# A change to a kernel

A Trainium2 kernel in raw Bass. Each change is traced through the code before it is run; then its result is given, and at the end why.

## The inputs

From the reference program:

~~~python
D_MODEL = 1024
BATCH = 1
SEQ = 512
DEPTH = 2
DEC_BATCH = 8
DEC_SEQ = 8
PAST_LEN = 1024
PAGE_SIZE = 128
N_A_LAYERS = DEPTH // 2
N_B_LAYERS = DEPTH - N_A_LAYERS
D_FF = 2816
CONV_WIDTH = 31
CONV_INNER = D_MODEL
GROUPS = ((128, 1), (512, 4), (2048, 16))
N_GROUPS = 3
HEADS_PER_GROUP = 8
HEAD_DIM = 64
ATTN_WIDTH = HEADS_PER_GROUP * HEAD_DIM
Q_WIDTH = N_GROUPS * ATTN_WIDTH
KV_WIDTH = N_GROUPS * 2 * ATTN_WIDTH
N_BUCKETS = 32
MAX_DISTANCE = 2048
QBLOCK = 128
EPS = 1e-6
NEG_INF = -1e30
kernel_name = "yoco_conformer_dilated_attn_step"
_drawn_inputs = setup_inputs
def setup_inputs(seed: int = 0) -> dict:
    key = jax.random.key(seed)
    ks = jax.random.split(key, 24)
    def nrm(k, shape, scale):
        return jax.random.normal(k, shape, jnp.float32) * scale
    def buf(w):
        return min(w, PAST_LEN)
    kvshape = (2, HEADS_PER_GROUP, HEAD_DIM)
    return {
        "x_prompt": nrm(ks[0], (BATCH, SEQ, D_MODEL), 1.0),
        "x_sample": nrm(ks[1], (DEC_BATCH, DEC_SEQ, D_MODEL), 1.0),
        "state_conv": nrm(ks[2], (N_A_LAYERS, DEC_BATCH, CONV_WIDTH - 1, CONV_INNER), 0.5),
        "cache_kv_w128": nrm(ks[3], (DEC_BATCH, buf(GROUPS[0][0])) + kvshape, 1.0),
        "cache_kv_w512": nrm(ks[4], (DEC_BATCH, buf(GROUPS[1][0])) + kvshape, 1.0),
        "cache_kv_w2048": nrm(ks[5], (DEC_BATCH, buf(GROUPS[2][0])) + kvshape, 1.0),
        "norms": 1.0 + nrm(ks[6], (DEPTH, 3, D_MODEL), 0.02),
        "ffn_w_in": nrm(ks[7], (DEPTH, 2, D_MODEL, 2 * D_FF), D_MODEL ** -0.5),
        "ffn_w_out": nrm(ks[8], (DEPTH, 2, D_FF, D_MODEL), D_FF ** -0.5),
        "conv_w_pw1": nrm(ks[9], (N_A_LAYERS, D_MODEL, 2 * CONV_INNER), D_MODEL ** -0.5),
        "conv_b_pw1": nrm(ks[10], (N_A_LAYERS, 2 * CONV_INNER), 0.02),
        "conv_w_dw": nrm(ks[11], (N_A_LAYERS, CONV_WIDTH, CONV_INNER), CONV_WIDTH ** -0.5),
        "conv_b_dw": nrm(ks[12], (N_A_LAYERS, CONV_INNER), 0.02),
        "conv_ln_g": 1.0 + nrm(ks[13], (N_A_LAYERS, CONV_INNER), 0.02),
        "conv_ln_b": nrm(ks[14], (N_A_LAYERS, CONV_INNER), 0.02),
        "conv_w_pw2": nrm(ks[15], (N_A_LAYERS, CONV_INNER, D_MODEL), CONV_INNER ** -0.5),
        "conv_b_pw2": nrm(ks[16], (N_A_LAYERS, D_MODEL), 0.02),
        "norm_kv": 1.0 + nrm(ks[17], (D_MODEL,), 0.02),
        "w_kv": nrm(ks[18], (D_MODEL, KV_WIDTH), D_MODEL ** -0.5),
        "attn_w_q": nrm(ks[19], (N_B_LAYERS, D_MODEL, Q_WIDTH), D_MODEL ** -0.5),
        "attn_w_o": nrm(ks[20], (N_B_LAYERS, ATTN_WIDTH, D_MODEL), ATTN_WIDTH ** -0.5),
        "rel_bias": nrm(ks[21], (N_BUCKETS, N_GROUPS * HEADS_PER_GROUP), 0.5),
        "norm_final": 1.0 + nrm(ks[22], (D_MODEL,), 0.02),
    }
def setup_inputs(seed=0):
    import zlib
    import numpy as np
    out = dict(_drawn_inputs(seed))
    spreads = {}
    factors = {'conv_ln_g': 4.029,
     'conv_ln_b': 4.637,
     'conv_b_pw2': 2.859,
     'norm_kv': 8.162,
     'norm_final': 8.045}
    for name, (base, spread) in spreads.items():
        noise = np.random.default_rng([zlib.crc32(name.encode()), seed]).standard_normal(out[name].shape)
        drawn = base * np.exp(spread * noise) if base else spread * noise
        out[name] = __import__('jax').numpy.asarray(drawn.astype(out[name].dtype))
    for name, factor in factors.items():
        out[name] = (out[name] * factor).astype(out[name].dtype)
    return out
~~~

## The kernel

This version passes the check below. Parts that the changes do not touch are left out, as marked.

~~~python
import concourse.bass as bass
from concourse import mybir
import numpy as np
f32, f32r = mybir.dt.float32, mybir.dt.float32r
ALU, ACT, AX = mybir.AluOpType, mybir.ActivationFunctionType, mybir.AxisListType
P = 128
D, FF, SEQ, NB, NT = 1024, 2816, 512, 8, 8
SMP = NB * NT
TOK = SEQ + SMP
HALF = TOK // 2
KD, KF = D // P, FF // P
CW = 31
# ... lines 13 to 15 left out
HEADS, HD, AW = 8, 64, 512
# ... lines 17 to 21 left out
TT = 5
# ... lines 23 to 26 left out
R_LEN = R0_LEN + 2 * R1_LEN
# ... lines 28 to 91 left out
def bias_onehots():
    one = np.zeros((33, R_LEN), np.float32)
    def put(col, ok, dist):
        one[np.where(ok, bucket(np.where(ok, dist, 0)), 32), col] = 1.0
# ... lines 96 to 119 left out
    rows = np.zeros((NT, P), np.float32)
# ... lines 121 to 125 left out
UNITS = 3 * NB
T_BANK, O_BANK = 5, 4
def prompt_unit(i):
    return divmod(i // 3 * 2 + i % 3, 4) if i % 3 < 2 else None
def sample_unit(i):
    return i // 3 if i % 3 == 2 else None
def sample_keys_of(s):
    e, x = divmod(s + 1, 3)
    return (e, x) if e < NB else None
def prompt_keys_of(s):
    j, g = divmod(s + 3, 6)
    return (j, g) if 0 < j < PAIRS and g < 3 else None
def turn_table():
    order = [(("kp", 0, g), "act") for g in range(3)]
    for s in range(-1, UNITS + 3):
# ... lines 141 to 147 left out
            order.append((("o", sample_unit(s - 3)), "dve"))
        if 0 <= s - 2 < UNITS:
            order += [(("p", s - 2, x), "act" if x == 1 else "dve") for x in range(3)]
    count, place = dict(act=0, dve=0), {}
    for q, (what, engine) in enumerate(order):
        count[engine] += 1
# ... lines 154 to 160 stand in the diff
    def mark(self, instruction):
        instruction.then_inc(self.sem, 1)
        self.n += 1
    def wait(self, back=0):
        at = self.n - back
        self.engine.wait_ge(self.sem, at if self.i is None else self.i * self.per + at)
    def loop(self, i, per):
        self.i, self.per, self.start = i, per, self.n
# ... lines 169 to 171 left out
def trunk_program(nc, I, O):
    sb0 = (nc.sbuf_usable_end - nc.sbuf_bytes_remaining + 63) // 64 * 64
    at = [sb0]
    def place(name, shape, dt=f32):
        t = nc.alloc_sbuf_tensor_at(name, shape, dt, offset=at[0])
        at[0] += (int(np.prod(shape[1:])) * 4 + 31) // 32 * 32
        return t
    xT = place("xT", [P, KD, 2, HALF])
    hH = place("hH", [P, KD, 2, HALF], f32r)
    hL = place("hL", [P, KD, 2, HALF], f32r)
# ... lines 182 to 184 left out
    rstd = place("rstd", [P, 2, HALF])
    par = place("par", [P, KD, NPAR])
    ident = place("ident", [P, P])
    ones = place("ones", [P, P])
    ta_at = at[0]
    ta = place("ta", [P, 2, HALF])
    tb = place("tb", [P, 2, HALF])
    eps = place("eps", [P, 1])
    rstdT = place("rstdT", [P, 8])
    keep = at[0]
    at[0] = rstd_at
    hSa = place("hSa", [P, 4, P], f32r)
    at[0] = ta_at
    junk = place("junk", [P, D])
    at[0] = ta_at
    hSb = place("hSb", [P, 4, P], f32r)
    at[0] = keep
# ... lines 202 to 205 left out
        at[0] = A0
# ... lines 207 to 210 left out
    at[0] = w_at
    wst = place("wst", [P, 4, 8 * P])
    at[0] = w_at + 10 * BLK * 4
    wHL = place("wHL", [P, 2, 2, 8 * P], f32r)
    wH, wL = wHL[:, :, 0, :], wHL[:, :, 1, :]
    at[0] = w_at + 4 * BLK * 4
    hlA = place("hlA", [P, 3, 2, BLK], f32r)
    at[0] = w_at + 4 * BLK * 4
    oWA = place("oWA", [P, 2 * NU * P], f32r)
    RAW = 10
    at[0] = w_at + RAW * BLK * 4
    raws = place("raws", [P, 3, 4 * BLK])
# ... lines 223 to 228 stand in the diff
    at[0] = A0 + 12 * BLK * 4
    tE = place("tE", [P, 3, KD // 2, 2, HALF], f32r)
    C0_ = at[0]
    actH, actL = place("actH", [P, NU, 2, HALF], f32r), place("actL", [P, NU, 2, HALF], f32r)
    assert at[0] <= A_END
    at[0] = C0_ + (2 * NU - 2) * TOK * 4
    diag = place("diag", [P, TT, P])
    assert at[0] <= A_END
    at[0] = sb0 + KD * TOK * 4
    tM = place("tM", [P, 4, KD // 2, 2, HALF], f32r)
    assert at[0] <= w_at
    def terms(skip, many, some):
        at[0] = C0_ + skip
        got = place(f"hM{many}{skip}", [P, many, 4, HALF]), place(f"hW{some}{skip}", [P, some, 4, HALF])
        assert at[0] <= A_END
        return got
    at[0] = C0_
    xr, parR = place("xr", [P, TT, D]), place("parR", [NPAR, D])
# ... lines 247 to 249 left out
    stR, ucat, cT, un, wR, wQ, id32 = region(
        ("stR", [120, 2, D]), ("ucat", [P, KD, UW]), ("cT", [P, KD, 2, HALF]),
        ("un", [P, KD, SMP]), ("wR", [P, NQ, KD, NS]), ("wQ", [P, 4, KD, NS]), ("id32", [P, 32]))
    c_at = A_END // 32 * 32 - 2 * KD * TOK * 4
    assert at[0] <= c_at
    at[0] = c_at
    cH, cL = place("cH", [P, KD, 2, HALF], f32r), place("cL", [P, KD, 2, HALF], f32r)
    at[0] = c_at
    uV, dW = place("uV", [P, 2, 4, VW]), place("dW", [P, 2, 4, NS, 32])
    assert at[0] <= c_at + 2 * KD * TOK * 4
    at[0] = A0
    cst = place("cst", [SMP, 2, D])
    at[0] = A0 + 2 * D * 4
    Rsb, sbias0 = place("Rsb", [24, R_LEN]), place("sbias0", [P, SC])
    at[0] = sb0 + KD * TOK * 4
# ... lines 265 to 277 left out
    at[0] = C0_
# ... lines 279 to 282 left out
    at[0] = A0 + (12 * 4 * P + 12 * SMP + 12 * 32 + 2 * 9 * AW) * 4
# ... lines 284 to 289 left out
    at[0] = H0
# ... lines 291 to 301 left out
    kn, vn = new_rows(ta), (new_rows(tb), new_rows(rstd))
    at[0] = H0
    yg, yst = place("yg", [P, KD, 2, HALF]), place("yst", [P, TT, D])
    assert at[0] <= w_at + 4 * BLK * 4
    ps = nc.alloc_psum_tensor("ps", [P, 8, 512], f32)
    def pair(p):
        return ps[:, 2 * p:2 * p + 2, 0:HALF]
    def tile(t, k):
        return t[:, k] if isinstance(k, int) else t[:, bass.ds(k, 1)].rearrange("p o a b -> p (o a) b")
    def tokens(t, k=None):
        return (t[:] if k is None else tile(t, k)).rearrange("p a b -> p (a b)")
# ... lines 313 to 320 left out
        return kk * P + (r if kk > 3 else 0)
    rvec = nc.dram_tensor("rvec", (24, R_LEN), f32, kind="Internal").ap()
    sbd = nc.dram_tensor("sbd", (P, SC), f32, kind="Internal").ap()
    kvs = nc.dram_tensor("kvs", (TOK, 6 * AW), f32, kind="Internal").ap()
    kvs3 = kvs.rearrange("t (g x) -> (t g) x", g=3)
    names = """par_in norms_in gain_t gain_ready xa_copied xs_t x_in0 x_in1 bias_in st_in rvec_out sbd_out sbias_in kv_out0 kv_out1 kv_copy cache_copy
# ... lines 327 to 333 stand in the diff
        b_in0 b_in1 t_mm t_act t_dve s_mm sm_ready p_ready dn_ready pn_ready pv_mm o_evac kc_in0 kc_in1 kc_in2
        vc_in0 vc_in1 yg_ready yt y_low y_high y_inv dve_self act_self pool_self""".split()
    S = {n: nc.alloc_semaphore(n) for n in names}
    w_in = [nc.alloc_semaphore(f"w_in{s}") for s in range(4)]
    HB, hn = {}, 0
    for name, k in (("pw1", 8), ("pw2", 8), ("kv", 8), ("q", 8), ("wo", 8)):
        HB[name] = hn
        hn += k
    XV = dict(ffn0_in=0, ffn0=1, pw1=2, ffn1_in=3, ffn1=4, kv=5, ffn2_in=5, ffn2=6, q=7, ffn3_in=8, ffn3=9, final=10)
    SQ = dict(pw1=1, ffn1_in=2, kv=3, ffn2_in=3, q=4, ffn3_in=5, final=6)
    GAIN = dict(ffn0_in=NORM, pw1=NORM + 1, ffn1_in=NORM + 2, kv=NORM_KV, ffn2_in=NORM + 3, q=NORM + 4,
                ffn3_in=NORM + 5, final=NORM_F)
    AFTER = ("pw1", "kv", "q", "final")
    ROUND = dict(ffn0_in=1, pw1=2, ffn1_in=3, ffn2_in=4, q=5, ffn3_in=6)
# ... lines 348 to 354 left out
    def parts(what, n, g, u, x):
        r = slot_row(n, g, u)
        if what[0] == "A":
            a, b = {"A1": (0, 1), "A2": (1, 3), "A3": (0, 3)}[what]
# ... lines 359 to 392 left out
    def _(sp):
        xp = I["x_prompt"][0].rearrange("(k p) n -> p k n", p=P)
        xs = I["x_sample"].rearrange("b t n -> (b t) n")
        def x_half(h):
            cols = slice(h * (D // 2), (h + 1) * (D // 2))
            sp.dma_start(xr[:, 0:4, cols], xp[:, :, cols]).then_inc(S[f"x_in{h}"], 16)
            sp.dma_start(xr[0:SMP, 4, cols], xs[:, cols]).then_inc(S[f"x_in{h}"], 16)
# ... lines 400 to 435 left out
        def after_units(n, ph):
            sp.wait_ge(S["f_ready"], split_no(n, 1, "SB", NU - 1))
# ... lines 438 to 548 left out
        for c in range(4, 12):
# ... lines 550 to 552 left out
            elif c < 8:
                if c == 7:
                    sp.wait_ge(S["std_ready"], ROUND["q"])
# ... lines 556 to 588 left out
        sp.wait_ge(S["sm_ready"], UNITS)
        stream("wo")
        sp.wait_ge(S["pv_mm"], UNITS)
# ... lines 592 to 596 left out
        for t in range(TT):
# ... lines 598 to 601 left out
            else:
                sp.dma_start(O["y_sample"].rearrange("b t n -> (b t) n"), yst[0:SMP, t, :]).then_inc(S["y_out"], 16)
        sp.wait_ge(S["y_out"], 16 * TT)
    @block.gpsimd
    def _(pool):
# ... lines 607 to 609 left out
        nc.gpsimd.affine_select(out=ident[:], in_=ident[:], compare_op=ALU.not_equal, fill=1.0, base=0,
                                pattern=[[-1, P]], channel_multiplier=1).then_inc(S["ident_ready"], 1)
        def squares(ph):
            n = SQ[ph] - 1
            for k in range(1, KD - (ph == "final")):
                pool.wait_ge(S["sq_in"], KD * n + k + 1)
                if k > 1:
                    pool.wait_ge(S["sq_added"], (KD - 2) * n + k - 1)
                nc.gpsimd.tensor_tensor(tokens(tb), tokens(tb), tokens(ta), ALU.add
                                        ).then_inc(S["sq_added" if k < KD - 1 else "sq_ready"], 1)
# ... lines 620 to 685 left out
        squares("ffn1_in")
        shift_cache(2, range(4, 8), "ffn1", 14, 35)
        squares("kv")
        for n in range(6):
# ... lines 690 to 693 left out
            pool.dma_start(kvs[SEQ:TOK, cols], kvst[0:SMP, n % 2, 4, :]).then_inc(out, 16)
        pool.wait_ge(S["kv_out0"], 16 * 6)
        pool.wait_ge(S["kv_out1"], 16 * 6)
        for g in range(3):
# ... lines 698 to 701 left out
            pool.dma_start(O[f"kv{g}_sample"][:, CACHE[g] - NT:].rearrange("b t v h d -> b t (v h d)"),
                           kvs[SEQ:TOK, cols].rearrange("(b t) n -> b t n", t=NT)).then_inc(S["kv_copy"], 16)
        shift_cache(1, ph="ffn2", start=7, every=17)
        squares("q")
        for i in range(UNITS):
            if prompt_unit(i):
                t, n = probabilities(i)
                pool.wait_ge(S["dn_ready"], i + 1)
# ... lines 710 to 716 stand in the diff
        me = Steps(act, S["act_self"])
        def split_high(c, s, size):
            if size is None:
                return
            if isinstance(c, int) and c < 2:
# ... lines 722 to 725 left out
            nc.scalar.copy(wH[:, s % 2, 0:size], wst[:, s, 0:size]).then_inc(S["w_h"], 1)
        def gain_high(ph, k):
            act.wait_ge(S["x_ready"], KD * XV[ph] + k + 1)
            g = column(k, GAIN[ph])
            if ph == "final":
                nc.scalar.mul(tokens(yg, k), tokens(xT, k), g).then_inc(S["yg_ready"], 1)
            else:
                nc.scalar.mul(tokens(hH, k), tokens(xT, k), g).then_inc(S["h_h"], 1)
        def square(ph, k):
            n = SQ[ph] - 1
            act.wait_ge(S["x_ready"], KD * XV[ph] + k + 1)
            if k > 1:
                act.wait_ge(S["sq_added"], (KD - 2) * n + k - 1)
            nc.scalar.activation(ta[:] if k else tb[:], xT[:, k], ACT.Square).then_inc(S["sq_in"], 1)
        def std(ph):
            act.wait_ge(S["ss_done"], SUMS[ph])
            nc.scalar.activation(rstd[:], pair(1), ACT.Sqrt, scale=1.0 / D, bias=eps[:, 0:1]
                                 ).then_inc(S["std_ready"], 1)
        def roots(n):
            if n == 0:
                me.wait()
                nc.scalar.activation(rstdT[:, 0:TT], rstdT[:, 0:TT], ACT.Sqrt, scale=1.0 / D, bias=eps[:, 0:1]
# ... lines 748 to 754 stand in the diff
                act.wait_ge(S["inv_done"], ROOT[n])
            act.wait_ge(S["t_ready"], term_no(n, KD // 2 - 1, 3))
            for t in range(4):
                nc.scalar.mul(diag[:, t], ident[:], rstdT[:, t:t + 1])
            nc.scalar.mul(diag[0:SMP, 4, 0:SMP], ident[0:SMP, 0:SMP], rstdT[0:SMP, 4:5]).then_inc(S["diag_ready"], 1)
        def scales_out(n, sample):
            act.wait_ge(S["bc_mm"], 2 * n + sample + 1)
            if sample:
                nc.scalar.copy(tokens(rstd)[:, SEQ:TOK], ps[:, 4, 0:SMP]).then_inc(S["std_ready"], 1)
            else:
                nc.scalar.copy(tokens(rstd)[:, 0:SEQ], ps[:, 4, :]).then_inc(S["bc_out"], 1)
        def std_tokens(ph):
            act.wait_ge(S["ssT_done"], ROUNDT[ph])
            nc.scalar.activation(rstdT[:, 0:TT], ps[:, 6, 0:TT], ACT.Sqrt, scale=1.0 / D, bias=eps[:, 0:1]
                                 ).then_inc(S["stdT_ready"], 1)
        def term_high(n, p, k):
            hM, hW = TERMS[n]
            m, w = p % hM.shape[1], p % hW.shape[1]
            ph = f"ffn{n}_in"
            act.wait_ge(S["x_ready"], KD * XV[ph] + 2 * p + k + 1)
            if k == 0 and p >= hW.shape[1]:
                act.wait_ge(S["t_ready"], term_no(n, p - hW.shape[1], 2))
            if k == 1 and p >= hM.shape[1]:
                act.wait_ge(S["t_ready"], term_no(n, p - hM.shape[1], 3))
            o = hW[:, w, 0:4:3] if k == 0 else hM[:, m, 0:3:2]
            nc.scalar.mul(o, xT[:, 2 * p + k], column(2 * p + k, GAIN[ph])).then_inc(S["t_x"], 1)
        def term_split_high(n, p, x):
            act.wait_ge(S["t_sum"], 3 * (KD // 2) * n + 3 * p + x)
            o, a = term_parts(n, p, x, 0)
            nc.scalar.copy(o, a).then_inc(S["t_h"], 1)
        def unit_high(n, g, what, u):
# ... lines 786 to 794 left out
            else:
                act.wait_ge(S["sums"], 3 * (unit_no(n, g, u) - 1) + (2 if what == "SA" else 3))
            o, a = parts(what, n, g, u, 0)
            nc.scalar.copy(o, a).then_inc(S["f_h"], 1)
        def out_high(n, g, m):
# ... lines 800 to 810 left out
            nc.scalar.copy(o, a).then_inc(S["f_h"], 1)
        def units_start(n, g, kinds=None):
            for what in kinds or KINDS[g]:
                unit_high(n, g, what, 0)
        def units(n, g):
            def silu(u):
                act.wait_ge(S["silu_in"], unit_no(n, g, u))
                nc.scalar.activation(ta[:], ta[:], ACT.Silu).then_inc(S["silu_done"], 1)
            def act_high(u):
                act.wait_ge(S["act_in"], unit_no(n, g, u))
                nc.scalar.copy(actH[:, u], tb[:]).then_inc(S["act_h"], 1)
            for u in range(NU):
# ... lines 823 to 832 left out
                nc.scalar.copy(cs[:, 0], ps[:, P_BANK["P1"], 0:HALF]).then_inc(S["p1_copied"], 1)
# ... lines 834 to 877 left out
        for row, name in ((B_DW, "conv_b_dw"), (LN_G, "conv_ln_g"), (LN_B, "conv_ln_b"), (B_PW2, "conv_b_pw2")):
# ... lines 879 to 893 left out
        def x_tile(k):
            act.wait_ge(S["x_t"], k + 1)
            nc.scalar.copy(tokens(xT, k)[:, 0:SEQ], ps[:, X_BANK[k], :]).then_inc(S["xa_copied"], 1)
# ... lines 897 to 918 left out
        def conv_out(n):
# ... lines 920 to 922 left out
            nc.scalar.activation(o[:, SEQ:TOK], ps[:, 1, 0:SMP], ACT.Identity, bias=b).then_inc(S["cp_ready"], 1)
        for ct in range(KD):
# ... lines 925 to 928 left out
            nc.scalar.activation(tb[:], tb[:], ACT.Sigmoid, bias=column(ct, B_PW1 + 1)).then_inc(S["glu_done"], 1)
            if ct > CD:
                conv_out(ct - 1 - CD)
        for n in range(4):
            rows = 30 if n < 2 else SMP
# ... lines 934 to 937 left out
        for k in range(KD):
# ... lines 939 to 941 left out
            nc.scalar.activation((ta, tb)[k % 2][:], cT[:, k], ACT.Square).then_inc(S["csq_ready"], 1)
# ... lines 943 to 949 left out
        for k in range(KD):
            act.wait_ge(S["ln_in"], k + 1)
            me.mark(nc.scalar.activation(cT[:, k], cT[:, k], ACT.Silu, scale=par[:, k:k + 1, LN_G],
                                         bias=par[:, k:k + 1, LN_B]))
            me.wait()
            nc.scalar.copy(cH[:, k], cT[:, k]).then_inc(S["h_h"], 1)
# ... lines 956 to 983 left out
        act.wait_ge(S["sq_ready"], SQ["kv"])
        for x in range(2):
            for src, c in ((hH, 0), (hL, SMP)):
                nx = nc.scalar.copy(hS[x][:, :, c:c + SMP], src[:, 4 * x:4 * x + 4, 1, HALF - SMP:HALF].bitcast(f32))
            nx.then_inc(S["hs_ready"], 1)
        for n in range(6):
            for s in range(4):
# ... lines 991 to 996 left out
                if s == 3:
# ... lines 998 to 1001 left out
                    nc.scalar.mul(kvst[0:SMP, n % 2, 4, :], ps[SMP:P, 4, :], rstdT[SMP:P, 4:5]).then_inc(S["kv_low"], 1)
# ... lines 1003 to 1021 left out
        def keys_sample(e, x, j):
# ... lines 1023 to 1025 left out
            nc.scalar.copy(kTs[:, j, a:a + n], turned(("ks", e, x, j))[:, 0:n]).then_inc(S["t_act"], 1)
# ... lines 1027 to 1039 left out
        for s in range(-1, UNITS + 3):
            if 0 <= s - 1 < UNITS:
# ... lines 1042 to 1049 left out
            if 0 <= s - 2 < UNITS:
                q, _, _ = TURN["p", s - 2, 1]
                act.wait_ge(S["t_mm"], q + 1)
                nc.scalar.copy(pT[:, 4:8, :].rearrange("p x n -> p (x n)"), turned(("p", s - 2, 1))
                               ).then_inc(S["t_act"], 1)
        act.wait_ge(S["pv_mm"], UNITS - 1)
        split_high(CB["wo"], 0, SIZE["wo"])
        act.wait_ge(S["o_evac"], UNITS - 1)
        for k in range(PAIRS):
            nc.scalar.copy(oH[:, k, 0], oT[:, k, 0]).then_inc(S["h_h"], 1)
        act.wait_ge(S["t_dve"], TURN["o", NB - 1][2])
        act.wait_ge(S["o_evac"], UNITS)
# ... lines 1062 to 1083 stand in the diff
            r = P if t < 4 else SMP
            if t == 0:
                act.wait_ge(S["y_inv"], 1)
            act.wait_ge(S["yt"], t + 1)
            nc.scalar.mul(yst[0:r, t, D // 2:D], ps[0:r, 2 * (t % 4) + 1, :], rstdT[0:r, t:t + 1]
                          ).then_inc(S["y_high"], 1)
    @block.vector
    def _(dve):
# ... lines 1092 to 1098 left out
        def gain_low(ph, k):
# ... lines 1100 to 1102 left out
            nc.vector.scalar_tensor_tensor(tile(hL, k), tile(xT, k), column(k, GAIN[ph]), tile(hH, k).bitcast(f32),
# ... lines 1104 to 1108 left out
        def invert_std(ph):
            dve.wait_ge(S["std_ready"], ROUND[ph])
            me.mark(nc.vector.reciprocal(rstd[:], rstd[:]))
            me.wait()
        def residual(ph, m, chunk, p, scale):
# ... lines 1114 to 1122 left out
            nx.then_inc(S["x_ready"], 1)
# ... lines 1124 to 1152 left out
        def sums_1_3(n, g, u):
            slot, count = LOAD[n, g, u]
            if u:
                dve.wait_ge(S["f_ready"], split_no(n, g, "SB", u - 1))
            elif g:
                dve.wait_ge(S["f_ready"], split_no(n, 0, "SB", NU - 1))
# ... lines 1159 to 1177 left out
        def units_start(n, g, kinds=None):
            for what in kinds or KINDS[g]:
                unit_low(n, g, what, 0)
        def units(n, g):
            B = P_BANK
            def sums_of_first(u):
# ... lines 1184 to 1186 left out
                nc.vector.tensor_tensor(cs[:, 1:3], ps[:, B["P6"]:B["P2"] + 1, 0:HALF],
                                        cs[:, 0:1].broadcast_to([P, 2, HALF]), ALU.add).then_inc(S["c11_out"], 1)
            def sums_of_second(u):
# ... lines 1190 to 1192 left out
                nc.vector.tensor_tensor(cs[:, 4:6], ps[:, B["P7"]:B["P5"] + 1, 0:HALF],
                                        cs[:, 1:2].broadcast_to([P, 2, HALF]), ALU.add).then_inc(S["u34_out"], 1)
            def up_sums(u):
                dve.wait_ge(S["f_mm"], product_no(n, g, "P4", u))
                dve.wait_ge(S["u34_out"], unit_no(n, g, u))
                nc.vector.tensor_tensor(tb[:, ::-1], ps[:, B["P5"]:B["P4"] + 1, 0:HALF],
                                        cs[:, 4:5].broadcast_to([P, 2, HALF]), ALU.add).then_inc(S["c22_out"], 1)
# ... lines 1200 to 1205 left out
            def gate_scale(u):
                dve.wait_ge(S["c12_out"], unit_no(n, g, u))
                if u == 0 and g == 0:
                    dve.wait_ge(S["std_ready"], ROUND[f"ffn{n}_in"])
                nc.vector.tensor_tensor(ta[:], cs[:, 2:4], rstd[:], ALU.mult).then_inc(S["silu_in"], 1)
            def gated(u):
                dve.wait_ge(S["c22_out"], unit_no(n, g, u))
                dve.wait_ge(S["silu_done"], unit_no(n, g, u))
                nc.vector.tensor_tensor(tb[:], ta[:], tb[:], ALU.mult).then_inc(S["act_in"], 1)
            def act_low(u):
                dve.wait_ge(S["act_h"], unit_no(n, g, u))
                nc.vector.tensor_tensor(actL[:, u], tb[:], actH[:, u].bitcast(f32), ALU.subtract
                                        ).then_inc(S["act_ready"], 1)
            for u in range(NU):
# ... lines 1220 to 1229 left out
                elif g == 0:
                    if n in ROOT:
                        dve.wait_ge(S["root_done"], ROOT[n])
                        nc.vector.reciprocal(rstdT[:, 0:TT], rstdT[:, 0:TT]).then_inc(S["inv_done"], 1)
# ... lines 1234 to 1269 left out
        def outputs(n, g):
            for m in range(KD):
# ... lines 1272 to 1277 left out
                if m >= 2:
                    dve.wait_ge(S["x_ready"], KD * XV[f"ffn{n}" if g == 0 else AFTER[n]] + m - 1)
# ... lines 1280 to 1285 left out
                nc.vector.tensor_tensor(xT[:, m], xT[:, m], px[m % 2], ALU.add).then_inc(S["x_ready"], 1)
# ... lines 1287 to 1297 left out
        nc.vector.memset(eps[:], EPS).then_inc(S["consts_ready"], 1)
# ... lines 1299 to 1301 left out
        def sample_part(g):
# ... lines 1303 to 1306 left out
            nc.vector.tensor_copy(o, ps[:, XS_BANK[g], 0:2 * SMP].rearrange("p (k n) -> p k n", k=2)
                                  ).then_inc(S["x_ready"], 2)
# ... lines 1309 to 1345 left out
        nc.vector.reduce_sum(id32[:], ident[:].rearrange("p (q i) -> p i q", q=NQ), AX.X).then_inc(S["wr_ready"], 1)
# ... lines 1347 to 1355 left out
        def taps(n):
            for x in range(done[0], min(done[0] + n, CD * CW)):
# ... lines 1358 to 1360 left out
                cs = c[:, SEQ:TOK].rearrange("p (b t) -> p b t", b=NB)
# ... lines 1362 to 1375 left out
        for ct in range(KD):
            size = NEXT_SIZE["pw1"] if ct == KD - 1 else SIZE["pw1"]
            for v in range(2):
# ... lines 1379 to 1383 left out
                nc.vector.tensor_tensor((ta, tb)[v][:], pair(2 + v), rstd[:], ALU.mult).then_inc(S["evac"], 1)
# ... lines 1385 to 1392 left out
            nc.vector.scalar_tensor_tensor(
                us[:, ct, :, 30:30 + NT], a[:, SEQ:TOK].rearrange("p (b t) -> p b t", b=NB), w,
                g[:, SEQ:TOK].rearrange("p (b t) -> p b t", b=NB), ALU.add, ALU.mult).then_inc(S["u_ready"], 1)
# ... lines 1396 to 1429 left out
        for n in range(6):
            for s in range(4):
                c = 4 * n + s + 2
                if n == 0 and s == 2:
                    dve.wait_ge(S["stdT_ready"], 1)
                    nc.vector.reciprocal(rstdT[:, 0:TT], rstdT[:, 0:TT]).then_inc(S["kv_evac"], 5)
# ... lines 1436 to 1438 left out
                if s == 3:
# ... lines 1440 to 1445 left out
                    dve.wait_ge(S["kv_low"], n + 1)
                    nc.vector.scalar_tensor_tensor(kvst[0:SMP, n % 2, 4, :], ps[0:SMP, 4, :], rstdT[0:SMP, 4:5],
                                                   kvst[0:SMP, n % 2, 4, :], ALU.mult, ALU.add).then_inc(S["kv_evac"], 1)
# ... lines 1449 to 1498 left out
        def values_out(i):
            dve.wait_ge(S["pv_mm"], i + 1)
            if prompt_unit(i):
                j, r = prompt_unit(i)
                o = tokens(oT, j)[:, 0:SEQ].rearrange("p (a r) -> p r a", r=4)
                nc.vector.tensor_copy(o[:, r, ::-1], ps[:, O_BANK, 0:P]).then_inc(S["o_evac"], 1)
            else:
                nc.vector.tensor_scalar(oSs[:], ps[:, O_BANK, 0:P], inv[:, i, 0:1], None, ALU.mult
                                        ).then_inc(S["o_evac"], 1)
# ... lines 1508 to 1534 left out
        for s in range(-1, UNITS + 3):
# ... lines 1536 to 1551 left out
            if 0 <= s - 1 < UNITS:
# ... lines 1553 to 1555 left out
            if 0 <= s - 2 < UNITS:
# ... lines 1557 to 1562 left out
        for m in range(KD + 2):
            if m < KD:
                residual("wo", m, CB["wo"] + m // 2, WO_PAIR[m], 1.0)
# ... lines 1566 to 1568 left out
            if 1 <= m <= KD:
                term_sums(3, *divmod(m - 1, 2))
            if m >= 2:
                p, k = divmod(m - 2, 2)
                for x in ((1,), (2, 3))[k]:
# ... lines 1574 to 1581 stand in the diff
        dve.wait_ge(S["sq_added"], (KD - 2) * n + KD - 2)
        nc.vector.tensor_tensor(tb[:], tb[:], ta[:], ALU.add).then_inc(S["sq_ready"], 1)
        dve.wait_ge(S["stdT_ready"], 2)
        nc.vector.reciprocal(rstdT[:, 0:TT], rstdT[:, 0:TT]).then_inc(S["y_inv"], 1)
        dve.wait_ge(S["y_inv"], 1)
        for t in range(TT):
            r = P if t < 4 else SMP
            dve.wait_ge(S["yt"], t + 1)
            nc.vector.tensor_scalar(yst[0:r, t, 0:D // 2], ps[0:r, 2 * (t % 4), :], rstdT[0:r, t:t + 1], None, ALU.mult
                                    ).then_inc(S["y_low"], 1)
    @block.tensor
    def _(pe):
# ... lines 1594 to 1599 left out
        def halves(p):
            return [ps[:, 2 * p + t, 0:HALF] for t in range(2)]
        def square_sum(bank=2):
            for t in range(2):
                nx = nc.tensor.matmul(ps[:, bank + t, 0:HALF], ones[:], tb[:, t, :], start=True, stop=True)
            return nx
        def square_sum_tokens(bank=6):
            t_ = tokens(tb)
# ... lines 1608 to 1611 left out
        def in_phase(ph):
            n, cb, mb = CHUNKS[ph] // 4, CB[ph], MB[ph]
            def body(i, first):
                if first:
                    pe.wait_ge(S["px_ready"], out_no(2, 1, KD - 2))
                for s in range(4):
                    pe.wait_ge(S["w_ready"], i * 4 + (cb + s + 1))
                    pe.wait_ge(S["evac"], i * 4 + (mb + s + 1))
                    if first and s == 3:
                        pe.wait_ge(S["std_ready"], ROUND[ph])
# ... lines 1622 to 1627 left out
                    if first and s == 0:
                        pe.wait_ge(S["sq_ready"], SQ[ph])
                        square_sum().then_inc(S["ss_done"], 1)
# ... lines 1631 to 1633 left out
        WEIGHTS = {**{x: (hlA[:, q, 0], hlA[:, q, 1]) for q, x in enumerate(("P1", "P4", "P2"))},
                   **{x: (hlS[:, q, 0], hlS[:, q, 1]) for q, x in enumerate(("P6", "P7", "P5", "P3"))}}
        TERM = {"P1": tE[:, 0], "P5": tE[:, 1], "P6": tE[:, 2], "P2": tM[:, 0], "P7": tM[:, 1], "P3": tM[:, 2],
                "P4": tM[:, 3]}
        def quarter(what, p):
            out = ps[:, P_BANK[what], 0:HALF]
# ... lines 1640 to 1646 left out
        def product(what):
            for p in range(KD // 2):
                quarter(what, p)
        def parameters():
            pe.wait_ge(S["par_in"], 16 * 8)
            for k in range(KD):
# ... lines 1653 to 1658 stand in the diff
                if p == 0:
                    pe.wait_ge(S["f_ready"], split_no(n, 0, {"P1": "A1", "P2": "A2", "P4": "A2", "P6": "SA", "P7": "SA",
                                                             "P5": "SB", "P3": "SB"}[what], 0))
                pe.wait_ge(S["t_ready"], term_no(n, p, {"P1": 1, "P5": 1, "P6": 2}.get(what, 3)))
                quarter(what, p)
            if n == 2:
# ... lines 1665 to 1673 left out
            else:
                if n == 0:
                    pe.wait_ge(S["x_ready"], KD)
                    pe.wait_ge(S["gain_ready"], 1)
                for p in range(3):
                    for what in ("P1", "P6", "P2"):
                        part(what, p)
                    if p == 0:
# ... lines 1682 to 1688 stand in the diff
                    parameters()
                pe.wait_ge(S["x_ready"], x + KD)
# ... lines 1691 to 1696 stand in the diff
            if n == 0:
                pe.wait_ge(S["par_ready"], 1)
            nc.tensor.matmul(ps[:, 4, :], ones[:], diag[:, 0:4].rearrange("p a b -> p (a b)"), start=True, stop=True
                             ).then_inc(S["bc_mm"], 1)
        def units(n, g):
# ... lines 1702 to 1705 left out
            else:
                ready("A1", 0)
                pe.wait_ge(S["px_ready"], out_no(n, 0, KD - 2))
                product("P1")
                ready("A2", 0)
# ... lines 1711 to 1713 left out
                ready("SB", 0)
# ... lines 1715 to 1718 left out
            def cycle(i, u):
# ... lines 1720 to 1722 left out
                pe.wait_ge(S["f_ready"], at(split_no(n, g, "A1" if u == 1 else "A3", u), 3))
                pe.wait_ge(S["p1_copied"], at(before, 1))
                product("P1")
                if u == 1:
                    if g == 0:
                        pe.wait_ge(S["bc_out"], n + 1)
                        nc.tensor.matmul(ps[:, 4, 0:SMP], ones[0:SMP, :], diag[0:SMP, 4, 0:SMP], start=True, stop=True
                                         ).then_inc(S["bc_mm"], 1)
# ... lines 1731 to 1735 left out
                pe.wait_ge(S["f_ready"], at(split_no(n, g, "SA", u), 3))
                product("P6")
                product("P7")
                pe.wait_ge(S["f_ready"], at(split_no(n, g, "SB", u), 3))
# ... lines 1740 to 1747 left out
        def outputs(n, g):
            pe.wait_ge(S["u34_out"], unit_no(n, g, NU - 1))
            def body(i, first):
                for m in range(2):
                    pe.wait_ge(S["f_ready"], i * 2 + split_no(n, g, "out", m))
                    if not first:
                        pe.wait_ge(S["x_ready"], i * 2 + (KD * XV[f"ffn{n}" if g == 0 else AFTER[n]] + m - 1))
                    for k in range(NU):
                        if first and m == 0 and k in (0, NU - 1):
                            pe.wait_ge(S["act_ready"], unit_no(n, g, NU - 2 if k == 0 else NU - 1))
# ... lines 1758 to 1768 left out
        pe.wait_ge(S["ident_ready"], 1)
# ... lines 1770 to 1775 left out
        for k in range(KD):
# ... lines 1777 to 1780 left out
            elif k == 7:
                pe.wait_ge(S["x_ready"], 4)
# ... lines 1783 to 1807 left out
        def convolve(n):
# ... lines 1809 to 1820 left out
            for k in range(NS):
                for g in range(4):
                    x = uV[:, s, g, 30 + SEQ:30 + SEQ + NB * (30 + NT) - 2]
                    x = bass.AP(x.tensor, x.offset + 4 * k, [list(x.ap[0]), [30 + NT, NB], [1, NT]])
                    nx = nc.tensor.matmul(ps[32 * g:32 * g + 32, 1, 0:SMP].rearrange("p (b t) -> p b t", b=NB),
                                          dW[:, s, g, k, :], x, start=k == 0, stop=k == NS - 1,
                                          tile_position=(0, 32 * g))
# ... lines 1828 to 1839 left out
        for c in range(16):
# ... lines 1841 to 1850 left out
            if c == 0:
                pe.wait_ge(S["sq_ready"], SQ["pw1"])
                square_sum().then_inc(S["ss_done"], 1)
            if c in (1, 2):
                state_tiles(c - 1)
            if c % 2 and (c - 3) // 2 >= CD:
                convolve((c - 3) // 2 - CD)
                if (c - 3) // 2 > CD:
                    if (c - 3) // 2 == CD + 1:
                        pe.wait_ge(S["std_ready"], ROUND["pw1"])
# ... lines 1861 to 1920 left out
        for m in range(2, KD):
            pe.wait_ge(S["w_ready"], CB["pw2"] + m + 1)
            pe.wait_ge(S["x_ready"], KD * XV["ffn1_in"] + m - 1)
# ... lines 1924 to 1928 left out
        def kv_columns(n, first):
            for s in range(4):
# ... lines 1931 to 1933 left out
                for t in range(TT):
                    if s == 0 and not first:
                        pe.wait_ge(S["kv_evac"], n * 5 + (t + 1))
                    if t == 4 and first and s % 2 == 0:
                        pe.wait_ge(S["hs_ready"], s // 2 + 1)
# ... lines 1939 to 1951 left out
                if first and s == 1:
                    pe.wait_ge(S["sq_ready"], SQ["kv"])
                    square_sum_tokens().then_inc(S["ssT_done"], 1)
# ... lines 1955 to 2032 left out
        def values(i):
            pe.wait_ge(S["t_act"], TURN["p", i, 1][2])
            pe.wait_ge(S["t_dve"], TURN["p", i, 2][2])
            if i:
                pe.wait_ge(S["o_evac"], i)
            if prompt_unit(i):
# ... lines 2039 to 2041 left out
                for kk in range(6):
                    for h in range(2):
                        q = slice(HD * h, HD * (h + 1))
                        nx = nc.tensor.matmul(ps[q, O_BANK, 0:P], vin[j % 2][:, kk if kk < 4 else 4 * (kk - 3) + r, q],
                                              pT[:, 6 * h + kk, :], start=kk == 0, stop=kk == 5,
                                              tile_position=(0, HD * h))
# ... lines 2048 to 2058 left out
        def sample_out(i):
            out = bank_for(("o", sample_unit(i)))
            pe.wait_ge(S["o_evac"], i + 1)
            nc.tensor.transpose(out[:, 0:P], oSs[:], ident[:]).then_inc(S["t_mm"], 1)
# ... lines 2063 to 2065 left out
        for s in range(-1, UNITS + 3):
# ... lines 2067 to 2081 left out
            if 0 <= s - 2 < UNITS:
                for x in range(3):
                    turn(s - 2, x)
        def wo_half(m, t):
            for k in range(PAIRS):
                if m == 0:
                    pe.wait_ge(S["h_ready"], HB["wo"] + PAIRS * t + k + 1)
                cols = slice(k * 2 * P + m % 2 * P, k * 2 * P + m % 2 * P + P)
                out, wh, wl = ps[:, 2 * WO_PAIR[m] + t, 0:HALF], wH[:, m // 2 % 2, cols], wL[:, m // 2 % 2, cols]
                nc.tensor.matmul(out, wh, oH[:, k, t, :], start=k == 0, stop=False)
                nc.tensor.matmul(out, wh, oL[:, k, t, :], start=False, stop=False)
# ... lines 2093 to 2109 stand in the diff
            r = P if t < 4 else SMP
            return nc.tensor.transpose(ps[0:r, 2 * (t % 4) + k // 4, k % 4 * P:(k % 4 + 1) * P],
                                       ygf[:, k, t * P:t * P + r], ident[:])
        pe.wait_ge(S["yg_ready"], KD - 1)
        for t in range(2):
            for k in range(KD - 1):
                turn_out(t, k)
        pe.wait_ge(S["sq_ready"], SQ["final"])
        square_sum_tokens().then_inc(S["ssT_done"], 1)
# ... lines 2119 to 2121 left out
        for t in range(2, TT):
            if t == 3:
                pe.wait_ge(S["stdT_ready"], 2)
            elif t == 4:
# ... lines 2126 to 2131 left out
_OUTS = (("y_prompt", (1, SEQ, D)), ("y_sample", (NB, NT, D)), ("conv_prompt", (1, 1, CW - 1, D)),
         ("conv_sample", (1, NB, CW - 1, D)), ("kv0_prompt", (1, 128, 2, HEADS, HD)),
# ... lines 2134 to 2148 left out
~~~

## The check

Each version is built for the chip and then run in the instruction-level simulator with its race detector on. The run must end, and the outputs must be finite and agree with the reference within bounds. A version can fail by a data race, a semaphore race, a deadlock, NaN or inf, wrong values, a read of memory that it has not written, or a refusal by the build. The simulator fills memory that was never written with NaN and refuses most reads of bytes that still belong to an earlier tile.

## Change 1, to the kernel above

~~~diff
--- before.py
+++ after.py
@@ -154,7 +154,7 @@
         place[what] = (q, engine, count[engine])
     return [what for what, _ in order], place
 TURNS, TURN = turn_table()
-WO_PAIR = (2, 0, 3, 1, 2, 3, 0, 1)
+WO_PAIR = (0, 1, 3, 0, 1, 3, 0, 1)
 class Steps:
     def __init__(self, engine, sem):
         self.engine, self.sem, self.n, self.i, self.per = engine, sem, 0, None, 0
@@ -223,6 +223,7 @@
     hlS, cs = region(("hlS", [P, 4, 2, BLK], f32r), ("cs", [P, 6, HALF]))
     assert at[0] <= A0 + 12 * BLK * 4
     px = (cs[:, 0:2], cs[:, 2:4])
+    sum_rows = cs[0:64, 4:6].rearrange("p a b -> p (a b)")[:, 0:TOK - 2 * P]
     at[0] = A0
     oWB = place("oWB", [P, 2 * NU * P], f32r)
     oW = (oWA, oWB)
@@ -327,7 +328,7 @@
         state_copy conv_out y_out w_h w_ready pe_chunk wo_even evac x_ready h_h h_ready
         f_in0 f_in1 f_in2 sums f_h f_ready f_mm fo_mm t_x t_sum t_h t_ready p1_copied c11_out u34_out c22_out
         c12_out silu_in px_ready
-        sq_in sq_added sq_ready ss_done std_ready ssT_done stdT_ready silu_done act_in act_h act_ready kv_low hs_ready root_done inv_done diag_ready bc_mm bc_out ident_ready
+        sq_in sq_added sq_ready ss_done std_ready ssT_done stdT_ready silu_done act_in act_h act_ready kv_low hs_ready row_out root_done inv_done diag_ready bc_mm bc_out ident_ready
         consts_ready par_t par_ready x_t b_mm b_ev sel_ready glu_done st_t st_ready u_ready u_t u_ev
         c_ready mu_mm cc_ready csq_ready var_mm lnstd_ready ln_in kv_evac wr_ready wq_in taps_ready uv_in0 uv_in1 uv_gp0 uv_gp1
         conv_mm cp_ready un_ready q_ready k_in v_in0 v_in1
@@ -710,7 +711,6 @@
                 for h in range(2):
                     nx = nc.gpsimd.tensor_scalar(t[:, h, 0:n], t[:, h, 0:n], inv[:, i, h:h + 1], 1.0, ALU.mult, ALU.mult)
                 nx.then_inc(S["pn_ready"], 1)
-        squares("ffn3_in")
         squares("final")
     @block.scalar
     def _(act):
@@ -748,7 +748,8 @@
                                      ).then_inc(S["root_done"], 1)
                 return
             act.wait_ge(S["ss_done"], SUMS[f"ffn{n}"])
-            nc.scalar.activation(rstdT[:, 0:TT], ps[:, 4, 0:TT], ACT.Sqrt, scale=1.0 / D, bias=eps[:, 0:1]
+            a = HALF + SMP // 2 if n == 3 else 0
+            nc.scalar.activation(rstdT[:, 0:TT], ps[:, 4, a:a + TT], ACT.Sqrt, scale=1.0 / D, bias=eps[:, 0:1]
                                  ).then_inc(S["root_done"], 1)
         def scales(n):
             if n in ROOT:
@@ -1062,22 +1063,30 @@
         for k in range(PAIRS):
             nc.scalar.copy(oH[:, k, 1], oT[:, k, 1]).then_inc(S["h_h"], 1)
         split_high(CB["wo"] + 1, 1, SIZE["wo"])
+        units_start(3, 0, ("SA", "SB"))
+        def square_for_pe(k):
+            n = SQ["ffn3_in"] - 1
+            if k > 1:
+                act.wait_ge(S["sq_added"], (KD - 2) * n + k - 1)
+            nc.scalar.activation((tb, ta)[k % 2][:], xT[:, k], ACT.Square).then_inc(S["sq_in"], 1)
         for m in range(KD + 1):
             if m < KD:
                 if m % 2:
                     c = m // 2 + 2
                     split_high(CB["wo"] + c, c % 4, SIZE["wo"] if c < 4 else NEXT_SIZE["wo"])
                 term_high(3, *divmod(m, 2))
-                square("ffn3_in", m)
+                square_for_pe(m)
             if m:
                 p, k = divmod(m - 1, 2)
                 for x in ((1,), (2, 3))[k]:
                     term_split_high(3, p, x)
-            if m == 0:
-                units_start(3, 0, ("SA", "SB"))
-            elif m == 6:
+            if m == 4:
                 act.wait_ge(S["w_ready"], CB["wo"] + CHUNKS["wo"])
-                units_start(3, 0, ("A1", "A2"))
+                units_start(3, 0, ("A1",))
+            elif m == 5:
+                units_start(3, 0, ("A2",))
+        act.wait_ge(S["sq_ready"], SQ["ffn3_in"])
+        nc.scalar.copy(sum_rows, ps[0:64, 4, 0:TOK - 2 * P]).then_inc(S["row_out"], 1)
         feed_forward(3)
         std_tokens("final")
         for t in range(TT):
@@ -1574,8 +1583,10 @@
                     term_split_low(3, p, x)
             if m == 0:
                 units_start(3, 0, ("SA", "SB"))
-            elif m == 7:
-                units_start(3, 0, ("A1", "A2"))
+            elif m == 5:
+                units_start(3, 0, ("A1",))
+            elif m == 6:
+                units_start(3, 0, ("A2",))
         feed_forward(3)
         n = SQ["final"] - 1
         dve.wait_ge(S["sq_in"], KD * n + KD)
@@ -1653,6 +1664,26 @@
                 nx = nc.tensor.transpose(ps[:, 4, k * NPAR:(k + 1) * NPAR], parR[:, k * P:(k + 1) * P],
                                          ident[0:NPAR, 0:NPAR])
             nx.then_inc(S["par_t"], 1)
+        def add_square(k):
+            n, t = SQ["ffn3_in"] - 1, tokens((tb, ta)[k % 2])
+            pe.wait_ge(S["sq_in"], KD * n + k + 1)
+            for g, (a, b) in enumerate(((0, TOK - 2 * P), (2 * P, TOK))):
+                nx = nc.tensor.matmul(ps[32 * g:32 * g + 32, 4, 0:b - a], ones[:, 0:32], t[:, a:b], start=k == 0,
+                                      stop=k == KD - 1, tile_position=(0, 32 * g))
+            if k < KD - 2:
+                nx.then_inc(S["sq_added"], 1)
+            elif k == KD - 1:
+                nx.then_inc(S["sq_ready"], 1)
+        def turn_sums():
+            a = HALF + SMP // 2
+            pe.wait_ge(S["row_out"], 1)
+            for t in range(TT):
+                g, c = divmod(t, 2) if t < 4 else (1, 2)
+                rows, one = sum_rows[:, c * P:min(c * P + P, TOK - 2 * P)], ident[0:64, 32 * g:32 * g + 1]
+                r = rows.shape[1]
+                nc.tensor.matmul(ps[0:r, 4, a + t:a + t + 1], rows, one, start=True, stop=True)
+            nx = nc.tensor.matmul(ps[SMP:P, 4, a + 4:a + 5], rows, one, start=True, stop=True)
+            nx.then_inc(S["ss_done"], 1)
         def first_unit(n):
             x = KD * XV[f"ffn{n}_in"]
             def part(what, p):
@@ -1682,7 +1713,10 @@
                         pe.wait_ge(S["x_ready"], x + KD - 1)
                     for what in ("P7", "P5"):
                         part(what, p)
-                if n:
+                if n == 3:
+                    add_square(KD - 2)
+                    add_square(KD - 1)
+                elif n:
                     pe.wait_ge(S["sq_ready"], SQ[f"ffn{n}_in"])
                     square_sum_tokens(4).then_inc(S["ss_done"], 1)
                 else:
@@ -1691,6 +1725,8 @@
                 for p in range(3):
                     for what in ("P4", "P3"):
                         part(what, p)
+                if n == 3:
+                    turn_sums()
                 for what in FIRST[0]:
                     part(what, 3)
             pe.wait_ge(S["diag_ready"], n + 1)
@@ -2093,17 +2129,18 @@
                 nx = nc.tensor.matmul(out, wl, oH[:, k, t, :], start=False, stop=k == PAIRS - 1)
             return nx
         pe.wait_ge(S["w_ready"], CB["wo"] + 1)
-        pe.wait_ge(S["o_evac"], UNITS)
         wo_half(0, 0)
         wo_half(1, 0)
         for m in range(KD):
             if m % 2 == 0:
                 pe.wait_ge(S["w_ready"], CB["wo"] + m // 2 + 1)
-            if m >= 4:
-                pe.wait_ge(S["x_ready"], KD * XV["ffn3_in"] + WO_PAIR.index(WO_PAIR[m]) + 1)
+            if m >= 3:
+                pe.wait_ge(S["x_ready"], KD * XV["ffn3_in"] + m - 2)
             if m >= 2:
                 wo_half(m, 0)
             wo_half(m, 1).then_inc(S["wo_even" if m % 2 == 0 else "pe_chunk"], 1)
+            if m >= 2:
+                add_square(m - 2)
         feed_forward(3)
         ygf = yg[:].rearrange("p k a b -> p k (a b)")
         def turn_out(t, k):
~~~

### Trace

1. Hunks in order.
- `WO_PAIR` becomes (0,1,3,0,1,3,0,1): wo outputs use banks 0-1, 2-3 and 6-7; pair 2 (banks 4-5) is dropped.
- `sum_rows`: a [64, 320] view of `cs[0:64, 4:6]` (TOK = 576, HALF = 288, TOK − 2P = 320).
- New semaphore `row_out`.
- Pool: `squares("ffn3_in")` removed.
- ACT `roots`: for n = 3 it reads `ps[:, 4, 320:325]` (a = 288 + 32).
- ACT wo loop: SA/SB moved ahead of the loop; `square_for_pe` writes `tb`/`ta` alternately; A1 at m = 4, A2 at m = 5; bank 4 copied into `sum_rows`.
- DVE: A1 at m = 5, A2 at m = 6.
- PE: `add_square` (bank 4, partitions 0-63) and `turn_sums` (bank 4, columns 320-324) defined.
- PE `first_unit(3)`: `add_square(6)`, `add_square(7)`.
- PE `first_unit(3)`: `turn_sums()`.
- PE wo loop: `o_evac` wait removed, `x_ready` wait rewritten, `add_square(m - 2)` for m ≥ 2.

2. Semaphore counts. The removed Pool block waited on `sq_in` and `sq_added`, and gave `sq_added` six increments (k = 1..6) and `sq_ready` one. With n = SQ["ffn3_in"] − 1 = 4, `add_square` increments `sq_added` for k = 0..5 (24 → 30) and `sq_ready` at k = 7 (4 → 5). `squares("final")` waits from 6·5 + k − 1 onward, so the totals agree. `ss_done` gets one increment from `turn_sums`, replacing the one from `square_sum_tokens(4)`.

3. Reuse of `ta`/`tb`. `square_for_pe(2)` writes `tb` after `sq_added` ≥ 25, which is the last matmul of `add_square(0)`. k = 7 writes `ta` after ≥ 30, which is `add_square(5)`. The Trainium skill, "TensorE: Matmul & The Clock Gate", states that matmuls complete in program order, so the increment on g = 1 covers g = 0. The `x_ready` wait dropped from `square` is held by `term_high(3, *divmod(m, 2))` just before it, at `KD * XV[ph] + 2 * p + k + 1` = 64 + m + 1. Later writes to `ta`/`tb` (`gate_scale`, `up_sums`) follow products issued after `add_square(7)`. These waits cover each reuse.

4. Removed `pe.wait_ge(S["o_evac"], UNITS)`. Under the old table `wo_half(0, 0)` wrote pair 2, which is bank 4 = O_BANK. Now m = 0 writes bank 0 and m = 1 writes bank 2. The first PE write to bank 4 is `add_square(0)`, after `wo_half(0, 1)` waited on `h_ready` ≥ HB["wo"] + 5..8. Those follow the ACT copies `oH[:, k, 1]`, issued after `act.wait_ge(S["o_evac"], UNITS)`, so bank 4 is ordered.
Do banks 0 and 2 still have attention readers? ACT passed `pv_mm` ≥ 23 and `o_evac` ≥ 23 before the first-half `h_h` increments. Every PE attention matmul precedes wo, and `values(23)` waits on the turned probabilities of the last unit, so any score reads are finished. Bank 2 was written at this point in the old table as well (bank 0 at m = 1), so only bank 2 is new. The score banks are in lines left out.

5. wo bank reuse. m = 3 reuses pair 0 and waits `x_ready` ≥ 65, the residual of m = 0. m = 5 reuses pair 3 and waits 67, the residual of m = 2. m = 7 reuses pair 1 and waits 69, the residual of m = 4. Each wait names the previous holder of the pair.

6. Cycles in the wo loop. `add_square(m - 2)` needs ACT square m − 2, which needs residual m − 2, which needs `wo_half(m - 2, 1)`, already issued. PE at m = 6 waits for `w_ready` of chunk 3; ACT issues that `split_high` at its m = 3 before `square_for_pe(3)`. ACT's wait at m = 4 for `CB["wo"] + CHUNKS["wo"]` depends on the DVE low split, whose lines are left out. DVE at m = 5 runs residual 5 and the term splits for index 3 before A1; ACT supplies `term_split_high` for index 3 at its m = 4, before A1. A2 pairs ACT m = 5 with DVE m = 6 in the same way. The `f_h`/`f_ready` order stays SA, SB, A1, A2 on both engines. SA moved ahead of the loop waits on `sums` from DVE lines left out. No printed wait closes a cycle.
Do A1/A2 overwrite weights wo still reads? `hlA` occupies `w_at` + 4..10 BLK, while `wHL` starts at + 10 BLK, so the ranges are disjoint. The overlap is with `wst`, whose readers are finished by the `w_ready` wait kept ahead of A1.

7. Accumulation in bank 4. g = 0 writes quadrant 0 (tokens 0..319) and g = 1 writes quadrant 1 (tokens 256..575). The Trainium skill, "PSUM — Partial Sum Buffer", states that a first matmul clears bits over bank × written quadrants, so the two `start=k == 0` groups are independent. The output starts at partition 32g, matching `tile_position=(0, 32 * g)`. Does any other matmul touch bank 4 between k = 0 and k = 7? wo no longer uses it. P1, P6, P2, P7 and P5 run before `add_square(6)`. `P_BANK` is left out; the printed slices show P6..P2 and P7..P5 as two-bank ranges and P5:P4 adjacent. That gives P7, P5, P4 three consecutive banks. `units` writes `ps[:, 4, 0:SMP]` between P1 and P6, and the columns chosen in `turn_sums` (320+) lie above HALF. Together these suggest bank 4 belongs to P4 or P3, both run after `add_square(7)`.

8. That suggestion raises a question: after `add_square(7)` PE runs `part("P4", p)` and `part("P3", p)` for p = 0..2 with waits only on `f_ready`, `t_ready` and `x_ready`. Meanwhile ACT reads `ps[0:64, 4, 0:320]`, and `row_out` is waited only in `turn_sums`. If P4 or P3 used bank 4 this would collide. In the passing code, `square_sum_tokens(4)` writes columns 0..4 of bank 4 at this same point, and `roots` reads them on ACT with no printed wait before P4/P3. The bc matmul `ps[:, 4, :]` then overwrites the whole bank before the products are evacuated. Seven products therefore need the seven other banks, and bank 4 is free. This corrects the suggestion in step 7. The column offset only keeps clear of columns 0..319.

9. `turn_sums`. Row 0 of `sum_rows` holds tokens 0..319 and row 32 holds tokens 256..575. t = 0, 1 take row 0, columns 0..255. t = 2, 3 take row 32, columns 0..255, which are tokens 256..511. t = 4 takes columns 256..319, which are tokens 512..575, into partitions 0..63 and then 64..127. All of `ps[:, 4, 320:325]` is written before `roots(3)`, ordered by `ss_done`. All 64 × 320 source elements were written by `add_square`, and the ACT read completes before `row_out`.

10. `sum_rows` aliases `cs[:, 4:6]`. The last printed reader of `cs[:, 4:6]` was `up_sums` in ffn2, far earlier and chained through `x_ready`. The next writer, `sums_of_second(0)`, follows products issued after `turn_sums`. `cs` lies below `tE` by the assert. The copy is fp32 from PSUM to SBUF on ACT, and the matmul operands are fp32 in SBUF; both are legal.

11. Weighing. No fault follows from the printed lines. The riskiest new access is the ACT read of bank 4, closed by `act.wait_ge(S["sq_ready"], SQ["ffn3_in"])` before it and `pe.wait_ge(S["row_out"], 1)` after it. Next in risk are the early wo write to bank 2 and the moved SA/SB waits. The forecast is a pass.

Verdict before the run: it passes the check (chance of passing: 66 in 100).

### Result

The version passed the check. It also gave the right result on a Trainium2 chip.

## Why change 1 passed

A near version failed with a data race:

~~~text
PsumBankConflict: PSUM bank conflict (core 0): PE WRITE(ps) and the earlier PE WRITE(ps) both use PSUM bank 4, partitions 0-31, and nothing orders them: the earlier instruction is PE instruction #13331 and engine PE is only synchronized with PE instructions through #13311. PSUM collision: two Tensor Engine matmuls from different row tiles (stationary operands at SBUF partitions 0 and 32, tiling mode 32x128) write the same PSUM bank quadrant (partitions 0-127 and 0-127) without ordering. The PE array runs different row tiles of one tiling mode concurrently; on trn2 this is NRT error 1004 (PSUM_COLLISION) at 4 or more fp32 columns per matmul and silently wrong sums at 1-2 columns.
[cut]
~~~

From that version to this one:

~~~diff
--- before.py
+++ after.py
@@ -1668,5 +1668,5 @@
             n, t = SQ["ffn3_in"] - 1, tokens((tb, ta)[k % 2])
             pe.wait_ge(S["sq_in"], KD * n + k + 1)
-            for g, (a, b) in enumerate(((0, 2 * P), (2 * P, TOK))):
+            for g, (a, b) in enumerate(((0, TOK - 2 * P), (2 * P, TOK))):
                 nx = nc.tensor.matmul(ps[32 * g:32 * g + 32, 4, 0:b - a], ones[:, 0:32], t[:, a:b], start=k == 0,
                                       stop=k == KD - 1, tile_position=(0, 32 * g))
@@ -1678,13 +1678,10 @@
             a = HALF + SMP // 2
             pe.wait_ge(S["row_out"], 1)
-            for t in range(2):
-                nc.tensor.matmul(ps[:, 4, a + t:a + t + 1], sum_rows[0:32, t * P:(t + 1) * P], ident[0:32, 0:1],
-                                 start=True, stop=True, tile_position=(0, 0))
-            for t in range(2):
-                nc.tensor.matmul(ps[:, 4, a + 2 + t:a + 3 + t], sum_rows[32:64, t * P:(t + 1) * P], ident[32:64, 32:33],
-                                 start=True, stop=True, tile_position=(32, 0))
-            for q in range(2):
-                nx = nc.tensor.matmul(ps[SMP * q:SMP * q + SMP, 4, a + 4:a + 5], sum_rows[32:64, 2 * P:2 * P + SMP],
-                                      ident[32:64, 32:33], start=True, stop=True, tile_position=(32, SMP * q))
+            for t in range(TT):
+                g, c = divmod(t, 2) if t < 4 else (1, 2)
+                rows, one = sum_rows[:, c * P:min(c * P + P, TOK - 2 * P)], ident[0:64, 32 * g:32 * g + 1]
+                r = rows.shape[1]
+                nc.tensor.matmul(ps[0:r, 4, a + t:a + t + 1], rows, one, start=True, stop=True)
+            nx = nc.tensor.matmul(ps[SMP:P, 4, a + 4:a + 5], rows, one, start=True, stop=True)
             nx.then_inc(S["ss_done"], 1)
         def first_unit(n):
~~~

The weak spot is `turn_sums`: six one-column matmuls write bank 4 back to back with no wait between them. The Trainium skill, "PSUM — Partial Sum Buffer", states that two TensorE writes from different row tiles of one tiling mode into one bank × quadrant collide: error 1004 at four or more fp32 columns, silently wrong sums at one or two. The message states the same rule.

The near version broke it. `sum_rows[0:32, ...]` at `tile_position=(0, 0)` and `sum_rows[32:64, ...]` at `tile_position=(32, 0)` both wrote `ps[:, 4, ...]` on partitions 0-127. That fits "stationary operands at SBUF partitions 0 and 32, tiling mode 32x128", so #13331 is likely one of the two `sum_rows[0:32, ...]` matmuls, and the later write one of the two 128-partition `sum_rows[32:64, ...]` ones. Program order between matmuls does not keep row tiles apart. With one column each, the rule predicts silently wrong sums on a chip (not run).

The passing version holds through `rows, one = sum_rows[:, ...], ident[0:64, 32 * g:32 * g + 1]`. Every matmul contracts over partitions 0-63, so all six share one row tile, and the identity column selects row 0 or row 32. `add_square` shares bank 4 safely because its two groups are column tiles on different quadrants.

The trace in hindsight. Step 9 decided it, but only traced tokens and ordering; it never asked whether the six matmuls share a row tile, the risk the near version exposes. Step 11 ranked the ACT read of bank 4 first instead.

Step 4 is false in "Bank 2 was written at this point in the old table as well": the old first two halves wrote banks 4 and 0.

Steps 4, 6, 8 and 10 rested on left-out lines: the score banks, the DVE low split and `sums`, `P_BANK`, and the reader of `cs[:, 5]`. The pass settles these for the check: no race on banks 2 and 4, no cycle from the moved SA/SB.

To carry over. When a change adds several matmuls that write one PSUM bank × quadrant with no wait between them, compare the start partitions of their stationary operands. Different row tiles of one tiling mode that write one bank × quadrant need a wait or an explicit drain between them, or separate banks or quadrants, even for disjoint columns.
